# A change to a kernel

A Trainium2 kernel in raw Bass. Each change is traced through the code before it is run; then its result is given, and at the end why.

## The inputs

From the reference program:

~~~python
D_MODEL = 1024
BATCH = 1
SEQ = 128
DEPTH = 1
DEC_BATCH = 1
DEC_SEQ = 256
PAST_LEN = 128
GRID_W = 64
EPS = 1e-6
N_MOD = 6
A_HEADS = 8
A_HEAD_DIM = 64
A_V_DIM = 2 * A_HEAD_DIM
A_QK_W = A_HEADS * 2 * A_HEAD_DIM
A_V_W = A_HEADS * A_V_DIM
Q_BLOCK = 128
ROPE_BASE = 10000.0
S_INNER = 2 * D_MODEL
S_HEADDIM = 64
S_HEADS = S_INNER // S_HEADDIM
S_GROUPS = 4
S_HPG = S_HEADS // S_GROUPS
S_STATE = 128
S_CONV = 3
S_CHUNK = 128
S_CONV_CH = S_INNER + 2 * S_GROUPS * S_STATE
N_EXPERTS = 16
EC_FACTOR = 2
D_FF = 2 * D_MODEL
IN_SIZES = (A_QK_W, A_QK_W, A_V_W, S_INNER, S_CONV_CH, 2 * S_HEADS, 2 * D_MODEL)
IN_SPLIT = tuple(sum(IN_SIZES[:i + 1]) for i in range(len(IN_SIZES) - 1))
IN_WIDTH = sum(IN_SIZES)
kernel_name = 'hybrid_diffattn_ssd_ec_diffusion_step'
~~~

The reference program's inputs, by name, type and shape:

~~~text
x_prompt: float32 [1, 128, 1024]
x_sample: float32 [1, 256, 1024]
cache_k: float32 [1, 1, 128, 8, 128]
cache_v: float32 [1, 1, 128, 8, 128]
state_ssd: float32 [1, 1, 2, 32, 64, 128]
c: float32 [1, 1024]
c_ctx: float32 [1024]
w_ada: float32 [1, 1024, 6144]
b_ada: float32 [1, 6144]
g_pre_mix: float32 [1, 1024]
g_post_mix: float32 [1, 1024]
g_pre_ffn: float32 [1, 1024]
g_post_ffn: float32 [1, 1024]
w_in: float32 [1, 1024, 10304]
lam_q1: float32 [1, 64]
lam_k1: float32 [1, 64]
lam_q2: float32 [1, 64]
lam_k2: float32 [1, 64]
w_subln: float32 [1, 128]
conv_w: float32 [1, 3, 3072]
conv_b: float32 [1, 3072]
dt_bias: float32 [1, 2, 32]
a_log: float32 [1, 2, 32]
d_skip: float32 [1, 32]
w_ssd_norm: float32 [1, 2048]
w_o_attn: float32 [1, 1024, 1024]
w_o_ssd: float32 [1, 2048, 1024]
w_out: float32 [1, 1024, 1024]
w_router: float32 [1, 1024, 16]
w_gate: float32 [1, 16, 1024, 2048]
w_up: float32 [1, 16, 1024, 2048]
w_down: float32 [1, 16, 2048, 1024]
~~~

## The kernel

This version passes the check below. Parts that the changes do not touch are left out, as marked.

~~~python
import math
from contextlib import ExitStack
import numpy as np
import concourse.bass as bass
from concourse import mybir
F32 = mybir.dt.float32
U32 = mybir.dt.uint32
ALU = mybir.AluOpType
ACT = mybir.ActivationFunctionType
AX = mybir.AxisListType
P = 128
NT = 3
NTOK = NT * P
D = 1024
KT = D // P
EPS = 1e-6
CW = 512
A_HEADS, A_HD, A_VD = 8, 64, 128
# ... lines 19 to 55 left out
MIXER_CHUNKS = mixer_chunks()
# ... lines 57 to 123 left out
class Count:
    def __init__(self, eng, sem):
        self.eng, self.sem, self.n = eng, sem, 0
    def do(self, ins):
        self.n += 1
        return ins.then_inc(self.sem, 1)
    def settle(self):
        self.eng.wait_ge(self.sem, self.n)
def build(nc, t_in, t_out, consts, scratch):
    ctx = ExitStack()
    with ctx:
        arena = ctx.enter_context(nc.sbuf_tensor("arena", [P, 53184], F32))
        psum = ctx.enter_context(nc.psum_tensor("psum", [P, 8, 512], F32))
        sems = {}
        def sem(name):
            if name not in sems:
                sems[name] = ctx.enter_context(nc.semaphore(name))
            return sems[name]
        def at(kib, *shape):
            n = int(np.prod(shape))
            off = int(kib * 256)
            assert off + n <= 53184, (kib, shape)
            v = arena[:, off:off + n]
            if len(shape) == 1:
                return v
            names = "abcd"[:len(shape)]
            return v.rearrange(f"p ({' '.join(names)}) -> p {' '.join(names)}",
                               **{k: s for k, s in zip(names[1:], shape[1:])})
# ... lines 152 to 181 left out
        mergedT = at(122, KT, NTOK)
# ... lines 183 to 218 left out
        vT = at(162, 4, D)
# ... lines 220 to 232 left out
        x = at(110, NT, D)
# ... lines 234 to 247 left out
        y = at(134, NT, D)
# ... lines 249 to 252 left out
        idx_s, idx_p = at(154, NE * CAP_S), at(99, NE * CAP_P)
        x2T = at(146, KT, NTOK)
        xe0 = at(162, KT, GE, HALF)
        stage_s, stage_p = at(146, D), at(150, D)
        sq_out = at(166, D)
        ysq_out = at(162, 2, CW)
        h_sb = at(156, 2, 2 * P)
# ... lines 260 to 265 stand in the diff
        diag = at(203.75, 2, 4, P)
        yg = at(178, NT, D)
        mod_rows = at(89.25, 2, CW)
        weight_slot = {0: slots[0], 1: slots[1], 2: slots[2], 3: slots[3], "a": slots[4], "b": at(134, KT, CW),
                       "c": early_7, "d": at(153, KT, CW), "e": at(170, KT, CW)}
        last_sq = at(32, 2, NT, CW)
        mixer_w, expert_w, dt_cols = t_in["mixer_chunks"], t_in["expert_chunks"], t_in["dt_columns"]
        NM = len(MIXER_CHUNKS)
        chunk_no = {c[0]: n for n, c in enumerate(MIXER_CHUNKS)}
        chunk_slot = [c[4] for c in MIXER_CHUNKS]
        slot_load = [chunk_slot[:n].count(s_) for n, s_ in enumerate(chunk_slot)]
        last_in_slot = [max([m for m in range(n) if chunk_slot[m] == s_], default=None) for n, s_ in enumerate(chunk_slot)]
        AT = {}
# ... lines 279 to 294 left out
        TILES = (1, 2, 0)
        pieces = [("index", "s"), ("index", "p"), ("turn", 0), ("turn", 1), ("turn", 2)]
# ... lines 297 to 301 left out
        def y_sq(t, half):
            n = {0: 44, 1: 28, 2: 30}[t] + half
            return stat[:, n:n + 1]
# ... lines 305 to 322 left out
        def _(pe):
            n_p, n_x, n_f, n_t = [0], [0], [0], [0]
            x_ring = [4, 4, 0]
            AT["chunk_end"] = {}
            def p_written():
                pe.wait_ge(sem("p_free"), n_p[0])
            def x_written():
                pe.wait_ge(sem("x_free"), n_x[0])
            def p_bank(k=1):
                n = n_p[0]
                n_p[0] += k
                if n + k > 4:
                    pe.wait_ge(sem("p_free"), n + k - 4)
                return psum[:, n % 4] if k == 1 else None
            def p_done(mm):
                mm.then_inc(sem("p_ready"), 1)
            def x_bank():
                n = n_x[0]
                n_x[0] += 1
                first, size, since = x_ring
                if n - since >= size:
                    pe.wait_ge(sem("x_free"), n - size + 1)
                return psum[:, first + (n - since) % size]
            def x_ring_is(first, size):
                x_written()
                x_ring[:] = first, size, n_x[0]
            def x_done(mm):
                mm.then_inc(sem("x_ready"), 1)
            def chunk(*key):
                n = chunk_no[key]
                slot = chunk_slot[n]
                pe.wait_ge(sem(f"w_in_slot{slot}"), 16 * (slot_load[n] + 1))
                return weight_slot[slot]
            def chunk_used(key, signal="p_ready", value=None):
                AT["chunk_end"][chunk_no[key]] = (signal, n_p[0] if value is None else value)
            def cm_tile(key, ct):
                w = chunk(*key)
                b = p_bank()
# ... lines 361 to 363 left out
                p_done(mm)
                if ct == 3:
                    chunk_used(key)
            def tm_tile(key, t):
                w = chunk(*key)
                b = p_bank()
# ... lines 370 to 372 left out
                p_done(mm)
                if t == 2:
                    chunk_used(key)
            def ada(n, b):
                w = chunk("ada", n)
# ... lines 378 to 382 left out
            def ada_cm(j):
                pe.wait_ge(sem(ada_at[j][0]), ada_at[j][1])
                b = x_bank()
# ... lines 386 to 388 left out
                x_done(mm)
                AT["ada_x"].append(n_x[0])
            def first_ada(n):
                p_done(ada(n, p_bank()))
                chunk_used(("ada", n))
                ada_at.append(("p_free", n_p[0]))
            ada_at = []
            AT["ada_x"] = []
            def transposes(blocks):
                b = x_bank()
                at_ = 0
                for src in blocks:
                    rows, width = src.shape[0], int(np.prod(src.shape[1:]))
                    mm = pe.transpose(b[0:width, at_:at_ + rows], src, ident[0:rows, 0:rows])
# ... lines 403 to 426 left out
                    pe.wait_ge(sem("p_free"), first_n + ct - 3)
# ... lines 428 to 464 left out
            pe.wait_ge(sem("p_free"), dt_at)
# ... lines 466 to 530 left out
                        pe.wait_ge(sem("x_free"), btm_at)
# ... lines 532 to 557 left out
                        pe.wait_ge(sem("x_free"), hT1_at)
# ... lines 559 to 575 left out
            pe.wait_ge(sem("x_free"), cm_at[5])
# ... lines 577 to 583 left out
            pe.wait_ge(sem("x_free"), cm_at[10])
            for ct in range(4):
                pe.wait_ge(sem("p_free"), gs + ct + 1)
# ... lines 587 to 589 left out
            pe.wait_ge(sem("vector_sum"), 3)
            for ct in range(4):
                pe.wait_ge(sem("p_free"), gs + 4 + ct + 1)
# ... lines 593 to 596 left out
            pe.wait_ge(sem("vector_sum"), 4)
            for ct in range(4):
                pe.wait_ge(sem("p_free"), gs + 8 + ct + 1)
# ... lines 600 to 602 left out
            pe.wait_ge(sem("vector_sum"), 6)
# ... lines 604 to 606 left out
            pe.wait_ge(sem("vector_sum"), 7)
# ... lines 608 to 612 left out
            pe.wait_ge(sem("vector_sum"), 8)
# ... lines 614 to 642 left out
            AT["v0"] = n_p[0]
# ... lines 644 to 646 left out
            v0, v1w = chunk("v", 0), chunk("v", 1)
            def v_part(b, a, w):
                for k in range(4):
                    mm = pe.matmul(b[:, :], a[:, k, :], w[:, k, :], start=k == 0, stop=k == 3)
                return mm
            p_done(v_part(p_bank(), h1T[:, 0:4, P:2 * P], v0[:, 0:4]))
            p_done(v_part(p_bank(), h1T[:, 4:8, P:2 * P], v0[:, 4:8]))
            pe.wait_ge(sem("vector_sum"), 11)
            p_done(v_part(p_bank(), v_s1, v_t1))
            pe.wait_ge(sem("vector_sum"), 15)
            p_done(v_part(p_bank(), v_s3, v1w[:, 0:4]))
            fill("q", 0)
            p_done(v_part(p_bank(), v_s2, v_t2))
            fill("k", 0)
            pe.wait_ge(sem("vector_sum"), 16)
            p_done(v_part(p_bank(), h1T[:, 4:8, 2 * P:3 * P], v0[:, 4:8]))
            chunk_used(("v", 0))
            x_done(v_part(x_bank(), v_s4, v1w[:, 4:8]))
            chunk_used(("v", 1), "x_ready", n_x[0])
            AT["v"] = n_p[0]
            assert n_p[0] % 2 == 0
            AT["attn"] = n_p[0]
            pe.wait_ge(sem("p_free"), AT["v"])
# ... lines 670 to 673 left out
            def scores(i):
                h, t = pairs[i]
                k0, kn = (0, P) if t == 0 else (P, NTOK)
                n = n_p[0]
# ... lines 678 to 680 left out
                p_bank(2)
                for m in range(2):
                    r = slice(m * A_HD, (m + 1) * A_HD)
                    mm = pe.matmul(psum[:, (n + m) % 4, 0:kn], qT[r, h, t * P:(t + 1) * P],
                                   kT[r, h, k0:k0 + kn], start=True, stop=True)
                    p_done(mm)
            def out_of_attn(ct, ks):
                w = chunk("o_attn", ct // 4)
# ... lines 689 to 696 left out
            for i in range(NA + 2):
# ... lines 698 to 701 left out
                if 1 <= i <= NA:
# ... lines 703 to 705 left out
                    aT_at.append(n_x[0])
                if i in middle:
                    fill(*middle[i])
                if i == NA:
                    AT["attn_end"] = n_p[0]
                if i >= NA:
                    ct = i - NA
                    n = n_p[0]
                    p_bank()
                    o_bank[ct] = n % 4
                    pe.wait_ge(sem("x_free"), o_at[NA - 4])
                    out_of_attn(ct, range(KT - 1))
                if 1 <= i <= NA:
                    h, t = pairs[i - 1]
                    pe.wait_ge(sem("x_free"), aT_at[i - 1])
                    b = x_bank()
# ... lines 722 to 725 left out
                    x_done(mm)
                if 2 <= i <= NA + 1:
                    pe.wait_ge(sem("on_ready"), i - 1)
                    transposes([o_sb[:, (i - 2) % 4, :]])
                    o_at.append(n_x[0])
# ... lines 731 to 734 left out
            def spread(n):
                pe.wait_ge(sem("diag_ready"), 4 * (n + 1))
                b = x_bank()
                x_done(pe.matmul(b[:, :], ones, diag[:, n % 2].rearrange("p q r -> p (q r)"), start=True, stop=True))
            AT["oTa"] = n_x[0]
            AT["aT_last"] = aT_at[-1]
            x_ring_is(4, 4)
            for j in range(2):
                for ct in range(4 * j, 4 * j + 4):
                    if ct >= 2:
                        n = n_p[0]
                        p_bank()
# ... lines 747 to 750 left out
                    p_done(mm)
# ... lines 752 to 755 left out
            b = x_bank()
            x_done(pe.matmul(b[:, 0:2 * NE], ones, wr_bias.rearrange("p c e -> p (c e)"), start=True, stop=True))
            pe.wait_ge(sem("merged_ready"), 2 * KT)
            AT["w_out"] = []
            def x_to_cm(t, j):
                pe.wait_ge(sem("xnew_ready"), 2 * TILES.index(t) + j + 1)
                transposes([x[:, t, k * P:(k + 1) * P] for k in range(4 * j, 4 * j + 4)])
                x2_at[t, j] = n_x[0]
            def router(t):
                b = x_bank()
                for k in range(KT):
                    if k % 4 == 0:
                        pe.wait_ge(sem("x_free"), x2_at[t, k // 4])
                    mm = pe.matmul(b[:, 0:NE], x2T[:, k, t * P:(t + 1) * P], wr_scaled[:, min(t, 1), k, :],
                                   start=k == 0, stop=k == KT - 1)
                x_done(mm)
# ... lines 772 to 780 stand in the diff
                        between[k]()
                    mm = pe.matmul(b[:, :], mergedT[:, k, t * P:(t + 1) * P], w_o[:, k, :],
                                   start=k == 0, stop=k == KT - 1)
                p_done(mm)
# ... lines 785 to 800 stand in the diff
            def sample_part(b, q, k):
                for t in (1, 2):
# ... lines 803 to 811 stand in the diff
            pe.wait_ge(sem("idx_ready"), 1)
            b = x_bank()
            x_done(pe.matmul(b[:, 0:GE * CAP_S], ones[0:NE, :], idx0_s[0:NE, :], start=True, stop=True))
            x_to_cm(0, 0)
            x_to_cm(0, 1)
            router(0)
            AT["routed"] = n_x[0]
            ada_cm(11)
            pe.wait_ge(sem("yg_ready"), 6)
            pe.wait_ge(sem("S0_ready"), 2)
            first_bank = p_bank()
# ... lines 823 to 828 left out
            p_done(mm)
            b = p_bank()
            for q in range(4):
                mm = sample_part(b, q, 4 + q)
            p_done(mm)
            pe.wait_ge(sem("idx_ready"), 2)
            b = x_bank()
            x_done(pe.matmul(b[:, 0:GE * CAP_P], ones[0:NE, :], idx0_p[0:NE, :], start=True, stop=True))
            pe.wait_ge(sem("S0_ready"), 3)
            for half in range(2):
                b = p_bank() if half else x_bank()
# ... lines 840 to 842 left out
                (p_done if half else x_done)(mm)
            pe.wait_ge(sem("p_free"), n_p[0] - 1)
            first_half_at = n_x[0]
            pe.wait_ge(sem("x_free"), first_half_at)
            pe.wait_ge(sem("pads_zero"), 1)
            def piece(kind, n):
# ... lines 849 to 852 left out
                if kind == "index":
# ... lines 854 to 856 left out
                elif kind == "turn" and n < 2:
# ... lines 858 to 860 left out
                elif kind == "turn":
# ... lines 862 to 865 left out
                elif kind == "xe_s":
# ... lines 867 to 869 left out
                elif kind == "xe_p":
# ... lines 871 to 881 left out
            def combine(g, half):
# ... lines 883 to 888 left out
                for n, t in enumerate(TILES):
                    bank = combine_banks(g)[half][n]
                    cols_ = slice(half * CW, (half + 1) * CW)
                    if t:
                        mm = pe.matmul(psum[:, bank, :], Gt_s[:, g, (t - 1) * P:t * P], stage_s[:, cols_], start=not final, stop=True)
                    else:
                        mm = pe.matmul(psum[:, bank, :], Gt_p[:, g, :], stage_p[:, cols_], start=not final, stop=True)
                    mm.then_inc(sem("comb_ready"), 1)
            def first_expert():
# ... lines 898 to 904 left out
                for c in range(EC):
# ... lines 906 to 910 left out
                    elif c < 7:
                        pe.wait_ge(sem(f"ff_slot{c - 1}"), 16)
                        w = slots[c - 1]
                    elif c == 7:
                        pe.wait_ge(sem("ff_early7"), 16)
                        w = early_7
                    elif c < 10:
# ... lines 918 to 930 left out
                    for k in range(KT):
                        if c == 0:
                            w_k = early_0a[:, k] if k < 6 else early_0b[:, k - 6]
                        elif c == 8:
                            w_k = early_8a[:, k] if k < 6 else early_8b[:, k - 6]
                        elif c == 9:
# ... lines 937 to 1075 left out
        def _(sp):
            sp.dma_start(x_cm.rearrange("p k n -> p (k n)"), t_in["x_cm"]).then_inc(sem("x_in"), 16)
            sp.dma_start(vecs, t_in["vectors"]).then_inc(sem("vec_in"), 16)
            def used(*key):
                name, value = AT["chunk_end"][chunk_no[key]]
                sp.wait_ge(sem(name), value)
            def load_first(half, name):
                sp.dma_start(slots[0][:, 4 * half:4 * half + 4].rearrange("p k n -> p (k n)"),
                             mixer_w[chunk_no["x", 4], :, 4 * half * CW:4 * (half + 1) * CW]).then_inc(sem(name), 16)
            for n in range(NM - 1):
# ... lines 1086 to 1094 left out
                    sp.wait_ge(sem("x_ready"), AT["y_over"])
                elif n == chunk_no["v", 1]:
                    sp.wait_ge(sem("p_ready"), AT["s1_used"])
                    sp.wait_ge(sem("vector_sum"), 5)
                if m is not None:
                    name, value = AT["chunk_end"][m]
                    sp.wait_ge(sem(name), value)
                sp.dma_start(weight_slot[slot].rearrange("p k n -> p (k n)"), mixer_w[n]).then_inc(sem(f"w_in_slot{slot}"), 16)
# ... lines 1103 to 1131 left out
            sp.wait_ge(sem("x_ready"), AT["aT_last"])
# ... lines 1133 to 1150 left out
            sp.wait_ge(sem("x_free"), AT["routed"])
# ... lines 1152 to 1192 left out
        def _(pool):
# ... lines 1194 to 1198 left out
            def store(dst, src, waits):
                pool.wait_ge(sem(waits[0]), waits[1])
                n_store[0] += 1
                pool.dma_start(dst, src).then_inc(sem("stored"), 16)
            pool.wait_ge(sem("ms_ready"), 1)
            pool.tensor_tensor(stat[:, 0:3], stat[:, 4:7], stat[:, 40:43], ALU.pow).then_inc(sem("rstd_ready"), 1)
            pool.wait_ge(sem("x_free"), AT["csT"])
# ... lines 1206 to 1226 left out
                    pool.wait_ge(sem("x_ready"), AT["y"][u - 2])
# ... lines 1228 to 1245 left out
            pool.tensor_tensor(t1, b12, b11, ALU.subtract).then_inc(sem("pool_sum"), 1)
            n_b = slot_load[chunk_no["o_ssd", 3]] + 1
            pool.wait_ge(sem("w_in_slotb"), 16 * n_b)
            pool.wait_ge(sem("vector_sum"), 1)
            pool.tensor_tensor(weight_slot[2][:, 0:4], weight_slot[2][:, 0:4], weight_slot["b"][:, 0:4], ALU.add)\
                .then_inc(sem("pool_sum"), 1)
            pool.wait_ge(sem("p_ready"), AT["v0"] + 1)
# ... lines 1253 to 1262 left out
            pool.wait_ge(sem("p_ready"), AT["scores"][-1])
# ... lines 1264 to 1269 left out
            pool.wait_ge(sem("x_ready"), AT["routed"])
# ... lines 1271 to 1279 left out
        def _(act):
            n_p, n_t, n_c = [0], [0], [0]
            use_of_conv = []
            def p_take():
                n = n_p[0]
                n_p[0] += 1
                act.wait_ge(sem("p_ready"), n + 1)
                return psum[:, n % 4]
            def p_free(ins):
                return ins.then_inc(sem("p_free"), 1)
# ... lines 1290 to 1295 left out
            act.activation(cond_t[:, 0:16], vec_a[:, 80:96], ACT.Tanh, scale=0.5).then_inc(sem("cond_t"), 1)
# ... lines 1297 to 1302 left out
                    act.wait_ge(sem("x_ready"), AT["ada_x"][j - 2])
# ... lines 1304 to 1311 left out
            def conv_in(i, ch):
# ... lines 1313 to 1318 left out
                act.wait_ge(sem("p_free"), n_p[0])
# ... lines 1320 to 1326 left out
            def z_in(g, t):
                b = p_take()
                p_free(act.activation(zs2[:, g % 2, t, :], b[:, :], ACT.Copy, scale=0.5))
                return n_p[0]
            def z_tanh(g, t, n):
                act.wait_ge(sem("p_free"), n)
                t_write()
                act.activation(th, zs2[:, g % 2, t, :], ACT.Tanh).then_inc(sem("t_ready"), 1)
            def items(todo):
                prev = None
                for it in [*todo, None]:
# ... lines 1338 to 1342 left out
                    elif it and it[0] == "z":
                        nxt = (z_tanh, it[1], it[2], z_in(it[1], it[2]))
                    elif it:
                        b = p_take()
                        p_free(act.activation(gsT[:, it[1], :], b[:, 0:NTOK], ACT.Tanh, scale=0.5))
# ... lines 1348 to 1356 left out
            for q in range(2):
                rows = slice(64 * q, 64 * q + 64)
# ... lines 1359 to 1372 left out
            def distances(u):
                g, t = units[u]
                for d in range(2):
                    n = 2 * u + d
                    act.wait_ge(sem(f"cs_in{n % 4}"), 16 * (n // 4 + 1))
                    for h in range(S_HPG):
                        e_ = ebuf[:, n % 4, h, :]
                        last = act.activation(e_, e_, ACT.Identity, scale=-1.0,
                                              bias=cs[:, t, 32 * d + 8 * g + h:32 * d + 8 * g + h + 1])
                    last.then_inc(sem("d_ready"), 1)
            def decays(u):
# ... lines 1384 to 1386 left out
                act.activation(e_, e_, ACT.Exp, scale=-1.0).then_inc(sem("e_ready"), 1)
                act.wait_ge(sem("x_free"), AT["cb"][u])
                for h in range(S_HPG):
                    last = act.activation(ebuf[:, 2 * (u % 2) + 1, h, :], cbm[:, u % 2, 0, :], ACT.Copy,
                                          scale=dt[:, t, 8 * g + h:8 * g + h + 1])
# ... lines 1392 to 1397 left out
            for u, (g, t) in enumerate(units):
# ... lines 1399 to 1404 left out
                act.activation(junk, y1[:, u % 2, :], ACT.Square, accum_out=stat[:, 36 + u % 2:37 + u % 2]).then_inc(sem("ysq_ready"), 1)
            for dst in (v1, proj4, v5):
                if dst is v5:
                    act.wait_ge(sem("ssd_over"), 1)
                for ct in range(4):
                    b = p_take()
                    p_free(act.activation(dst[:, ct], b[:, 0:HT], ACT.Copy, scale=0.5))
            n_f, n_rope = [0], [0]
            def filled(kind, n):
# ... lines 1414 to 1429 left out
                elif kind == "ga":
                    last = act.activation(gaT[:, n, :], b[:, 0:NTOK], ACT.Tanh, scale=0.5)
                else:
                    act.wait_ge(sem("x_ready"), AT["ada_x"][n - 2])
                    last = act.activation(mod_rows[:, n % 2, :], b[:, :], ACT.Copy)
                last.then_inc(sem("f_free"), 1)
            act.wait_ge(sem("merged_ready"), KT)
# ... lines 1437 to 1439 left out
            n_p[0] = AT["v"]
            filled("q", 0)
            filled("k", 0)
            def exps(i):
# ... lines 1444 to 1447 left out
                for m in range(2):
                    b = p_take()
                    p_free(act.activation(prob[:, i % 2, m, 0:kn], b[:, 0:kn], ACT.Exp, scale=A_HD ** -0.5,
                                          bias=neg_max[:, i % 2, m:m + 1], accum_out=row_sum[:, i % 2, m:m + 1]))
# ... lines 1452 to 1455 left out
                if i in middle:
                    filled(*middle[i])
                if i in ending:
                    filled(*ending[i])
            for i in range(KT):
                b = p_take()
# ... lines 1462 to 1470 stand in the diff
                m = TILES.index(t)
                act.wait_ge(sem("xnew_ready"), 2 * m + 2)
                if m:
                    act.wait_ge(sem("xsq_ready"), m)
                act.activation(sq_out, x[:, t, :], ACT.Square, scale=D ** -0.5, accum_out=stat[:, 32 + t:33 + t])\
                   .then_inc(sem("xsq_ready"), 1)
            def l_exp(t):
# ... lines 1478 to 1488 stand in the diff
            y_square(0, 0)
            y_square(0, 1)
            b = p_take()
            p_free(act.activation(late_row, b[:, :], ACT.Copy))
            x_square(0)
            def to_experts(half, cnd, o, cap):
                b = p_take()
                n_ = GE * cap
                for q in range(4):
                    k = 4 * half + q
                    last = act.activation(xe0[:, k, :, o:o + cap], b[:, q * n_:(q + 1) * n_].rearrange("p (e c) -> p e c", c=cap),
                                          ACT.Identity, scale=aff2[:, k, cnd:cnd + 1], bias=aff2[:, KT + k, cnd:cnd + 1])
# ... lines 1501 to 1506 left out
            def diagonals(n):
# ... lines 1508 to 1510 left out
                for q in range(4):
                    act.activation(diag[:, n % 2, q, :], ident, ACT.Copy,
                                   scale=gpost[:, KT + 4 * j + q, cnd:cnd + 1]).then_inc(sem("diag2_ready"), 1)
            def staged(e, bank, width, c0, qs=(0, 1)):
                i = e % GE
                for q in qs:
                    for dst, lo in ((stage_s, 0), (stage_p, CAP_S)):
                        cp = act.activation(dst[CAP_S * i:CAP_S * (i + 1), c0 + q * width:c0 + (q + 1) * width],
# ... lines 1519 to 1546 left out
            for j in range(2):
                for n, t in enumerate(TILES):
                    act.wait_ge(sem("comb_ready"), done + 3 * j + n + 1)
                    of = psum[:, combine_banks(NE // GE - 1)[j][n], :]
                    act.activation(last_sq[:, j, t, :], of, ACT.Square, scale=D ** -0.5,
                                   accum_out=y_sq(t, j)).then_inc(sem("last_sq_ready"), 1)
        @block.vector
        def _(dve):
            c = Count(dve, sem("dve_step"))
            n_x, n_t, n_c = [0], [0], [0]
            x_ring = [4, 4, 0]
            z_at = {}
            def x_take():
                n = n_x[0]
                n_x[0] += 1
                dve.wait_ge(sem("x_ready"), n + 1)
                first, size, since = x_ring
                return psum[:, first + (n - since) % size]
            def x_free(ins):
                return ins.then_inc(sem("x_free"), 1)
            def link(ins):
                c.do(ins)
                c.settle()
            def x_settle():
                dve.wait_ge(sem("x_free"), n_x[0])
# ... lines 1572 to 1588 left out
            b = x_take()
            x_free(dve.tensor_scalar(stat[:, 4:7], b[:, 0:3], 1.0 / D, EPS, ALU.mult, ALU.add))
# ... lines 1591 to 1596 left out
            by_rstd = x_take()[:, 0:NTOK].unsqueeze(1).broadcast_to([P, 4, NTOK])
# ... lines 1598 to 1600 left out
            def ada_cm(s):
                j = ADA_ORDER[s]
                m4 = mod[:, 4 * j:4 * j + 4, :]
                b = x_take()
# ... lines 1605 to 1608 left out
            def affine(dst, sc, sh, gain, lo=0, n=KT):
                dve.scalar_tensor_tensor(dst[:, lo:lo + n, :], mod[:, sc + lo:sc + lo + n, :], 1.0,
                                         wide(vec_a[:, gain + lo:gain + lo + n], 2), ALU.add, ALU.mult)
                return dve.tensor_copy(dst[:, KT + lo:KT + lo + n, :], mod[:, sh + lo:sh + lo + n, :])
# ... lines 1613 to 1632 left out
            dve.wait_ge(sem("x_ready"), n_x[0])
# ... lines 1634 to 1702 left out
            dve.wait_ge(sem("x_ready"), n_x[0])
            dve.tensor_tensor(tmp_a, t_tot, cs, ALU.subtract).then_inc(sem("cs_ready"), 1)
# ... lines 1705 to 1815 left out
            dve.wait_ge(sem("p_free"), AT["gs"])
# ... lines 1817 to 1822 left out
            dve.wait_ge(sem("p_ready"), gs + 4)
            for half in range(2):
                ks = slice(4 * half, 4 * half + 4)
                dve.tensor_tensor(weight_slot[0][:, ks], weight_slot[0][:, ks], weight_slot[2][:, ks], ALU.subtract)\
                   .then_inc(sem("vector_sum"), 1)
            dve.wait_ge(sem("w_in_slotb"), 16 * (slot_load[chunk_no["o_ssd", 3]] + 1))
            dve.wait_ge(sem("vector_sum"), 2)
            dve.tensor_tensor(weight_slot[2][:, 4:8], weight_slot[2][:, 4:8], weight_slot["b"][:, 4:8], ALU.add)\
               .then_inc(sem("vector_sum"), 1)
            dve.wait_ge(sem("pool_sum"), 1)
            dve.tensor_tensor(b12, b22, b12, ALU.subtract).then_inc(sem("vector_sum"), 1)
            dve.tensor_tensor(t2, b22, t1, ALU.subtract).then_inc(sem("vector_sum"), 1)
            dve.tensor_tensor(slots[4], weight_slot["b"], weight_slot[0], ALU.subtract).then_inc(sem("vector_sum"), 1)
            for i in range(4):
                dve.wait_ge(sem("p_free"), gs + 4 + i + 1)
                link(dve.tensor_tensor(proj4[:, i], proj4[:, i], v1[:, i], ALU.add))
                merge(i, 0, proj4[:, i])
            dve.wait_ge(sem("p_ready"), gs + 8)
            dve.wait_ge(sem("vector_sum"), 5)
            dve.tensor_tensor(b21, b21, t2, ALU.subtract).then_inc(sem("vector_sum"), 1)
            dve.wait_ge(sem("vector_sum"), 6)
            dve.tensor_tensor(weight_slot[1], weight_slot[1], slots[4], ALU.subtract).then_inc(sem("vector_sum"), 1)
            dve.wait_ge(sem("p_free"), gs + 12)
            for i in range(4):
# ... lines 1847 to 1852 left out
                c.do(dve.tensor_tensor(v5[:, i], v5[:, i], v1[:, i], ALU.add))
                merge(4 + i, HT, c22[:, i % 2])
            for i in range(4):
# ... lines 1856 to 1859 left out
                merge(4 + i, 0, proj4[:, i]).then_inc(sem("merged_ready"), 1)
            c.settle()
            for i in range(4):
# ... lines 1863 to 1865 left out
                merge(i, HT, v5[:, i]).then_inc(sem("merged_ready"), 1)
            x_ring[:] = 5, 3, n_x[0]
            n_rope = [0]
            def rope(kind, h):
                i = n_rope[0]
                n_rope[0] += 1
                dst = qT[:, h, P:NTOK] if kind == "q" else kT[:, h, 2 * P:4 * P]
                dve.wait_ge(sem("partner_ready"), i + 1)
                c.do(dve.tensor_tensor(dst, rope_raw[:, i % 2, :], cos_t, ALU.mult))
                c.do(dve.tensor_tensor(rope_tmp, rope_partner[:, i % 2, :], sin_t, ALU.mult))
                c.settle()
                dve.tensor_tensor(dst, dst, rope_tmp, ALU.add).then_inc(sem("rope_done"), 1)
# ... lines 1878 to 1880 left out
            def row_maxima(i):
                n = AT["scores"][i]
                dve.wait_ge(sem("p_ready"), n + 2)
# ... lines 1884 to 1887 left out
            def mix(j):
                n = keys(j)
                dve.wait_ge(sem("p_free"), AT["scores"][j] + 2)
                link(dve.reciprocal(inv_sum[:, j % 2, :], row_sum[:, j % 2, :]))
                c.do(dve.tensor_tensor(inv_sum[:, j % 2, 1:2], inv_sum[:, j % 2, 1:2], lam_t[:, 4:5], ALU.mult))
# ... lines 1893 to 1895 left out
            def v_token(n):
                dve.wait_ge(sem("p_ready"), AT["v0"] + n + 1)
                return psum[:, (AT["v0"] + n) % 4]
            def v_sum(n, dst, a, b):
                dve.tensor_tensor(dst, a, b, ALU.add if n == 11 else ALU.subtract).then_inc(sem("vector_sum"), 1)
            v0, v1w = weight_slot[2], weight_slot[3]
            a11, a12 = h1T[:, 0:4, P:2 * P], h1T[:, 4:8, P:2 * P]
            a21, a22 = h1T[:, 0:4, 2 * P:NTOK], h1T[:, 4:8, 2 * P:NTOK]
            c11, c12 = [vT[:, 2, j * CW:(j + 1) * CW] for j in range(2)]
            c21, c22v = [vT[:, 3, j * CW:(j + 1) * CW] for j in range(2)]
            for key in (("v", 0), ("v", 1)):
                n = chunk_no[key]
                dve.wait_ge(sem(f"w_in_slot{chunk_slot[n]}"), 16 * (slot_load[n] + 1))
            v_sum(9, v_t1, v1w[:, 0:4], v0[:, 0:4])
            dve.wait_ge(sem("vector_sum"), 9)
# ... lines 1911 to 1913 left out
            dve.wait_ge(sem("vector_sum"), 12)
            v_sum(13, v_s2, a22, v_s3)
            dve.wait_ge(sem("vector_sum"), 13)
# ... lines 1917 to 1919 left out
            dve.wait_ge(sem("p_free"), AT["v0"] + 2)
            dve.tensor_copy(c12, v_token(2)[:, :]).then_inc(sem("p_free"), 1)
            dve.wait_ge(sem("p_free"), AT["v0"] + 3)
            dve.tensor_tensor(c11, v_token(3)[:, :], c12, ALU.add).then_inc(sem("p_free"), 1)
            v_sum(16, v0[:, 4:8], v0[:, 4:8], v_t2)
            dve.tensor_copy(c22v, v_token(4)[:, :]).then_inc(sem("p_free"), 1)
            dve.tensor_copy(c21, v_token(5)[:, :]).then_inc(sem("p_free"), 1)
            rope("q", 0)
            dve.tensor_tensor(c12, v_token(6)[:, :], c12, ALU.add).then_inc(sem("p_free"), 1)
            dve.wait_ge(sem("p_free"), AT["v0"] + 7)
            link(dve.tensor_tensor(c21, c21, c12, ALU.add))
            c.do(dve.tensor_tensor(c12, c12, c22v, ALU.add))
            link(dve.tensor_tensor(c22v, c22v, c21, ALU.add))
            rope("k", 0)
            dve.tensor_tensor(c21, v_token(7)[:, :], c21, ALU.add).then_inc(sem("p_free"), 1)
            b = x_take()
            x_free(dve.tensor_tensor(c12, b[:, :], c12, ALU.add))
            row_maxima(0)
            for i in range(NA + 2):
                if i + 1 < NA:
                    row_maxima(i + 1)
                if 1 <= i <= NA:
                    j = i - 1
                    b = x_take()
# ... lines 1944 to 1946 left out
                if 1 <= i <= NA:
                    j = i - 1
                    b = x_take()
# ... lines 1950 to 1953 left out
                    dve.tensor_tensor_reduce(out=o_junk, in0=o_sb[:, j % 4, :], in1=o_sb[:, j % 4, :],
                                             scale=1.0 / A_VD, scalar=EPS, op0=ALU.mult, op1=ALU.add,
                                             accum_out=stat[:, 16 + j % 4:17 + j % 4]).then_inc(sem("oms_ready"), 1)
                if 2 <= i <= NA + 1:
                    h, t = divmod(i - 2, NT)
                    b = x_take()
# ... lines 1960 to 1971 left out
            x_ring[:] = 4, 4, n_x[0]
# ... lines 1973 to 1975 left out
            for cnd in range(2):
                c.do(dve.tensor_tensor(wr_scaled[:, cnd], wr, wide(aff2[:, 0:KT, cnd], NE), ALU.mult))
                c.do(dve.tensor_tensor(wr_shift[:, cnd], wr, wide(aff2[:, KT:2 * KT, cnd], NE), ALU.mult))
            c.settle()
# ... lines 1980 to 1983 left out
                                      None, ALU.mult).then_inc(sem("diag_ready"), 1)
            def merge(i):
                dve.wait_ge(sem("p_free"), AT["attn_end"] + i + 1)
                tv = proj_tmp[:, i % 2, :]
                link(dve.scalar_tensor_tensor(tv, gaT[:, i, :], 1.0, tv, ALU.add, ALU.mult))
                dve.tensor_tensor(mergedT[:, i, :], mergedT[:, i, :], tv, ALU.add).then_inc(sem("merged_ready"), 1)
# ... lines 1990 to 1998 stand in the diff
                    if not half:
                        diagonals(n + 2)
# ... lines 2001 to 2025 stand in the diff
                                             ALU.mult, ALU.add).then_inc(sem("xnew_ready"), 1)
            def x_mean(t):
                dve.wait_ge(sem("xsq_ready"), TILES.index(t) + 1)
                dve.tensor_scalar(stat[:, 4 + t:5 + t], stat[:, 32 + t:33 + t], EPS, None, ALU.add).then_inc(sem("ms3_ready"), 1)
            def x_turned(t, j):
                b = x_take()
                x_free(dve.tensor_copy(x2T[:, 4 * j:4 * j + 4, t * P:(t + 1) * P], b[:, :].rearrange("p (k n) -> p k n", n=P)))
            def logits(t):
                dve.wait_ge(sem("pow_done"), pw[0] + 2 * TILES.index(t) + 2)
                b = x_take()
                x_free(dve.scalar_tensor_tensor(lg[:, t, :], b[:, 0:NE], stat[:, t:t + 1], l_bias[:, min(t, 1), :], ALU.mult, ALU.add))
                x_settle()
                link(dve.tensor_reduce(l_max[:, t:t + 1], lg[:, t, :], AX.X, ALU.max))
                dve.tensor_scalar(lg[:, t, :], lg[:, t, :], l_max[:, t:t + 1], None, ALU.subtract).then_inc(sem("lgm_ready"), 1)
            def affinity(t):
                dve.wait_ge(sem("lge_ready"), TILES.index(t) + 1)
# ... lines 2042 to 2044 left out
                a_ = affT[0:NE, lo:lo + n]
                m8 = mx8[0:NE, o + 8 * r:o + 8 * r + 8]
                link(dve.max(m8, a_))
                link(dve.max_index(idx_u[0:NE, o + 8 * r:o + 8 * r + 8], m8, a_))
                if more:
                    link(dve.match_replace(a_, m8, a_, -1.0))
            def columns(dst, experts, o, cap):
# ... lines 2052 to 2074 stand in the diff
            x_free(dve.tensor_copy(affT[0:NE, P:NTOK], b[0:NE, 0:2 * P]))
            x_settle()
            for r in range(4):
                best(P, 2 * P, CAP_P, r, r < 3)
            link(dve.tensor_copy(idx_f[0:NE, CAP_P:CAP], idx_u[0:NE, CAP_P:CAP]))
            columns(idx0_s, GE, CAP_P, CAP_S)
            y_mean(0)
            gated(0, 1)
            x_new(0)
            b = x_take()
# ... lines 2085 to 2089 left out
            x_turned(0, 0)
            x_turned(0, 1)
            x_mean(0)
            logits(0)
            ada_cm(11)
            affinity(0)
            b = x_take()
# ... lines 2097 to 2102 left out
            b = x_take()
# ... lines 2104 to 2107 left out
            b = x_take()
# ... lines 2109 to 2120 left out
            def piece(kind, n):
# ... lines 2122 to 2124 left out
                if kind == "index" and n == "s":
# ... lines 2126 to 2132 left out
                elif kind == "index":
# ... lines 2134 to 2137 left out
                elif kind == "turn" and n < 2:
                    last = dve.tensor_copy(Gt_s[:, 2 * n:2 * n + 2, :].rearrange("p j t -> p (j t)"), b[:, :])
                elif kind == "turn":
                    last = dve.tensor_copy(Gt_p.rearrange("p j t -> p (j t)"), b[:, :])
                elif kind == "xe_s":
                    last = dve.tensor_scalar(xeT[:, n, :, 0:CAP_S], b[:, 0:(NE - GE) * CAP_S].rearrange("p (e c) -> p e c", c=CAP_S),
                                             aff2[:, n, 1:2], aff2[:, KT + n, 1:2], ALU.mult, ALU.add)
                elif kind == "xe_p":
# ... lines 2146 to 2150 left out
                else:
                    last = dve.tensor_copy(Gb[:, n // 2, (n % 2) * CW:(n % 2 + 1) * CW], b[:, :])
# ... lines 2153 to 2156 left out
            def combined(g, half):
                for n, t in enumerate(TILES):
# ... lines 2159 to 2210 left out
            def times_gate(n, half):
                t, cols_ = TILES[n], slice(half * CW, (half + 1) * CW)
# ... lines 2213 to 2267 left out
~~~

## The check

Each version is built for the chip and then run in the instruction-level simulator with its race detector on. The run must end, and the outputs must be finite and agree with the reference within bounds. A version can fail by a data race, a semaphore race, a deadlock, NaN or inf, wrong values, a read of memory that it has not written, or a refusal by the build. The simulator fills memory that was never written with NaN and refuses most reads of bytes that still belong to an earlier tile.

## Change 1, to the kernel above

~~~diff
--- before.py
+++ after.py
@@ -260,6 +260,10 @@
         sg = at(158, 2, 2 * P)
         h_wide, sg_wide = at(156, CW), at(158, CW)
         late_row = at(160, CW)
+        w_t1, w_t2, w_t3 = at(146, 4, CW), at(154, 4, CW), at(162, 4, CW)
+        w_s3, w_s1 = at(134, 4, P), at(136, 4, P)
+        m11, m12 = mergedT[:, 0:4, 2 * P:NTOK], mergedT[:, 4:8, 2 * P:NTOK]
+        m21, m22 = mergedT[:, 0:4, P:2 * P], mergedT[:, 4:8, P:2 * P]
         Gb = at(170, 2, D)
         xeT = at(178, KT, NE - GE, CAP)
         Gt_p, Gt_s = at(196, 4, P), at(198, 4, 2 * P)
@@ -772,9 +776,6 @@
             x2_at = {}
             def mixer_out(t, j, between={}):
                 w_o = chunk("out", j)
-                n = 2 * TILES.index(t) + j
-                if n >= 4:
-                    pe.wait_ge(sem("yg_ready"), n - 3)
                 b = p_bank()
                 for k in range(KT):
                     if k in between:
@@ -785,16 +786,24 @@
                 AT["w_out"].append(n_p[0])
                 if t == TILES[-1]:
                     chunk_used(("out", j))
-            mixer_out(1, 0)
-            mixer_out(1, 1)
-            mixer_out(2, 0)
-            x_to_cm(1, 0)
-            x_to_cm(1, 1)
-            mixer_out(2, 1)
-            router(1)
-            def turn_sample():
-                x_to_cm(2, 0)
-                x_to_cm(2, 1)
+            AT["w0"] = n_p[0]
+            w0, w1 = chunk("out", 0), chunk("out", 1)
+            p_done(v_part(p_bank(), m11, w0[:, 0:4]))
+            pe.wait_ge(sem("vector_sum"), 20)
+            p_done(v_part(p_bank(), w_s3, w_t3))
+            p_done(v_part(p_bank(), m12, w0[:, 4:8]))
+            pe.wait_ge(sem("vector_sum"), 21)
+            p_done(v_part(p_bank(), w_s1, w_t1))
+            pe.wait_ge(sem("vector_sum"), 22)
+            p_done(v_part(p_bank(), w_s3, w_t2))
+            pe.wait_ge(sem("vector_sum"), 23)
+            p_done(v_part(p_bank(), m22, w_t1))
+            pe.wait_ge(sem("vector_sum"), 24)
+            x_done(v_part(x_bank(), w_s1, w1[:, 4:8]))
+            AT["w_x"] = n_x[0]
+            def turn(t):
+                x_to_cm(t, 0)
+                x_to_cm(t, 1)
             def sample_affinity():
                 pe.wait_ge(sem("affin_ready"), 2)
                 transposes([affin[:, 1, :], affin[:, 2, :]])
@@ -803,9 +812,9 @@
                     mm = pe.matmul(b[:, q * P:(q + 1) * P], x[:, t, k * P:(k + 1) * P], S0_s[:, t - 1, :],
                                    start=t == 1, stop=t == 2)
                 return mm
-            mixer_out(0, 0, {2: turn_sample, 6: lambda: router(2)})
-            mixer_out(0, 1, {2: sample_affinity})
-            pe.wait_ge(sem("yg_ready"), 3)
+            mixer_out(0, 0, {3: lambda: turn(1), 6: lambda: turn(2)})
+            router(1)
+            mixer_out(0, 1, {2: lambda: router(2), 7: sample_affinity})
             p_done(ada(11, p_bank()))
             chunk_used(("ada", 11))
             ada_at.append(("p_free", n_p[0]))
@@ -1462,9 +1471,12 @@
                 if i >= 2:
                     act.wait_ge(sem("merged_ready"), KT + i - 1)
                 p_free(act.activation(proj_tmp[:, i % 2, :], b[:, 0:NTOK], ACT.Copy, scale=0.5))
+            def y_square_of(t, j, signal, value):
+                act.wait_ge(sem(signal), value)
+                act.activation(ysq_out[:, j, :], y[:, t, j * CW:(j + 1) * CW], ACT.Square, scale=D ** -0.5,
+                               accum_out=y_sq(t, j)).then_inc(sem("ysq_done"), 1)
             def y_square(t, j):
-                if t != TILES[0]:
-                    act.wait_ge(sem("p_free"), n_p[0] - 1)
+                act.wait_ge(sem("p_free"), n_p[0])
                 b = p_take()
                 p_free(act.activation(ysq_out[:, j, :], b[:, :], ACT.Square, scale=D ** -0.5, accum_out=y_sq(t, j)))
             def x_square(t):
@@ -1478,11 +1490,12 @@
                 act.wait_ge(sem("lgm_ready"), TILES.index(t) + 1)
                 act.activation(lg[:, t, :], lg[:, t, :], ACT.Exp, accum_out=l_sum[:, t:t + 1]).then_inc(sem("lge_ready"), 1)
             act.wait_ge(sem("x_free"), AT["oTa"])
-            y_square(1, 0)
-            y_square(1, 1)
+            y_square_of(2, 0, "p_free", AT["w0"] + 3)
+            y_square_of(1, 1, "vector_sum", 25)
+            y_square_of(1, 0, "p_free", AT["w0"] + 6)
+            n_p[0] = AT["w0"] + 6
+            y_square_of(2, 1, "x_free", AT["w_x"])
             x_square(1)
-            y_square(2, 0)
-            y_square(2, 1)
             x_square(2)
             l_exp(1)
             l_exp(2)
@@ -1990,9 +2003,24 @@
             dve.wait_ge(sem("stored"), 32 * S_GROUPS + 16 + 16 * (P // 16))
             diagonals(0)
             diagonals(1)
+            def w_sum(n, dst, a, b):
+                dve.tensor_tensor(dst, a, b, ALU.add if n in (21, 25) else ALU.subtract).then_inc(sem("vector_sum"), 1)
+            w0, w1 = weight_slot[chunk_slot[chunk_no["out", 0]]], weight_slot[chunk_slot[chunk_no["out", 1]]]
             for half in range(2):
                 for i in range(4 * half, 4 * half + 4):
                     merge(i)
+                    if i == 4:
+                        for j in range(2):
+                            n = chunk_no["out", j]
+                            dve.wait_ge(sem(f"w_in_slot{chunk_slot[n]}"), 16 * (slot_load[n] + 1))
+                        w_sum(17, w_t1, w1[:, 0:4], w0[:, 0:4])
+                    elif i == 5:
+                        dve.wait_ge(sem("vector_sum"), 17)
+                        w_sum(18, w_t2, w1[:, 4:8], w_t1)
+                    elif i == 6:
+                        w_sum(19, w_t3, w1[:, 4:8], w1[:, 0:4])
+                        dve.wait_ge(sem("merged_ready"), KT + 7)
+                        w_sum(20, w_s3, m11, m21)
                 for n in (2 * half, 2 * half + 1):
                     b = x_take()
                     x_free(dve.tensor_copy(Gb[:, n // 2, (n % 2) * CW:(n % 2 + 1) * CW], b[:, :]))
@@ -2001,25 +2029,31 @@
             b = x_take()
             x_free(dve.tensor_copy(l_bias, b[:, 0:2 * NE].rearrange("p (c e) -> p c e", e=NE)))
             dve.wait_ge(sem("merged_ready"), 2 * KT)
+            w_sum(21, w_s1, m21, m22)
             x_settle()
             dve.memset(lam_t[:, 6:7], 0.0).then_inc(sem("attn_over"), 1)
             dve.wait_ge(sem("x_again"), 32)
+            def sample_gated(t, j, n):
+                dve.wait_ge(sem("ysq_done"), n)
+                cols_ = slice(j * CW, (j + 1) * CW)
+                dve.tensor_tensor(y[:, t, cols_], y[:, t, cols_], Gb[:, 1, cols_], ALU.mult).then_inc(sem("yg_ready"), 1)
             def gated(t, j):
-                n = 2 * TILES.index(t) + j
-                at_ = AT["w_out"][n]
+                at_ = AT["w_out"][j]
                 dve.wait_ge(sem("p_free"), at_)
                 cols_ = slice(j * CW, (j + 1) * CW)
                 dve.tensor_tensor(y[:, t, cols_], psum[:, (at_ - 1) % 4], Gb[:, min(t, 1), cols_], ALU.mult)\
                    .then_inc(sem("yg_ready"), 1)
             def y_mean(t):
-                m = TILES.index(t)
-                dve.wait_ge(sem("p_free"), AT["w_out"][2 * m + 1])
+                if t:
+                    dve.wait_ge(sem("ysq_done"), 2 + t)
+                else:
+                    dve.wait_ge(sem("p_free"), AT["w_out"][1])
                 dve.tensor_scalar(stat[:, 24 + t:25 + t], y_sq(t, 0), EPS, y_sq(t, 1), ALU.add, ALU.add)\
                    .then_inc(sem("ms2_ready"), 1)
             def x_new(t):
                 m = TILES.index(t)
                 dve.wait_ge(sem("pow_done"), pw[0] + 2 * m + 1)
-                dve.wait_ge(sem("yg_ready"), 2 * m + 2)
+                dve.wait_ge(sem("yg_ready"), (3, 4, 6)[m])
                 for j in range(2):
                     cols_ = slice(j * CW, (j + 1) * CW)
                     dve.scalar_tensor_tensor(x[:, t, cols_], y[:, t, cols_], stat[:, 20 + t:21 + t], x[:, t, cols_],
@@ -2052,23 +2086,47 @@
                 iv = idx_f[0:NE, o:o + cap].unsqueeze(1).broadcast_to([NE, experts, cap])
                 dve.tensor_tensor(dst[0:NE, :].rearrange("p (e c) -> p e c", c=cap), iv,
                                   wide(ident[0:NE, 0:experts], cap), ALU.mult).then_inc(sem("idx_ready"), 1)
-            gated(1, 0)
-            gated(1, 1)
+            def w_token(n):
+                dve.wait_ge(sem("p_ready"), AT["w0"] + n + 1)
+                return psum[:, (AT["w0"] + n) % 4]
+            c21, c22w = [y[:, 1, j * CW:(j + 1) * CW] for j in range(2)]
+            c11, c12 = [y[:, 2, j * CW:(j + 1) * CW] for j in range(2)]
+            dve.wait_ge(sem("p_free"), AT["w0"])
+            dve.tensor_copy(c12, w_token(0)[:, :]).then_inc(sem("p_free"), 1)
+            dve.tensor_copy(c21, w_token(1)[:, :]).then_inc(sem("p_free"), 1)
+            w_sum(22, w_s3, m22, w_s3)
+            dve.wait_ge(sem("p_free"), AT["w0"] + 1)
+            dve.tensor_tensor(c11, w_token(2)[:, :], c12, ALU.add).then_inc(sem("p_free"), 1)
+            dve.tensor_copy(c22w, w_token(3)[:, :]).then_inc(sem("p_free"), 1)
+            w_sum(23, w_t1, w0[:, 4:8], w_t2)
+            dve.wait_ge(sem("vector_sum"), 22)
+            w_sum(24, w_s1, m12, w_s3)
+            sample_gated(2, 0, 1)
+            dve.tensor_tensor(c12, w_token(4)[:, :], c12, ALU.add).then_inc(sem("p_free"), 1)
+            dve.wait_ge(sem("p_free"), AT["w0"] + 5)
+            link(dve.tensor_tensor(c21, c21, c12, ALU.add))
+            c.do(dve.tensor_tensor(c12, c12, c22w, ALU.add))
+            c.settle()
+            w_sum(25, c22w, c22w, c21)
+            dve.tensor_tensor(c21, w_token(5)[:, :], c21, ALU.add).then_inc(sem("p_free"), 1)
+            sample_gated(1, 1, 2)
+            sample_gated(1, 0, 3)
             y_mean(1)
+            b = x_take()
+            x_free(dve.tensor_tensor(c12, b[:, :], c12, ALU.add))
             x_new(1)
-            gated(2, 0)
+            sample_gated(2, 1, 4)
+            y_mean(2)
             x_mean(1)
             x_turned(1, 0)
             x_turned(1, 1)
-            gated(2, 1)
-            y_mean(2)
             x_new(2)
+            x_turned(2, 0)
+            x_turned(2, 1)
             logits(1)
             x_mean(2)
+            logits(2)
             affinity(1)
-            x_turned(2, 0)
-            x_turned(2, 1)
-            logits(2)
             affinity(2)
             gated(0, 0)
             b = x_take()
~~~

### Trace

1. The diff, hunk by hunk.
 - Layout: adds `w_t1/w_t2/w_t3` at KiB 146/154/162 (8 KiB each), `w_s3`, `w_s1` at 134 and 136 (2 KiB each), and four views of `mergedT`.
 - PE: drops the `yg_ready` waits in `mixer_out` and before `ada(11)`. Tiles 1 and 2 now come from six p-bank products and one x-bank product, gated by `vector_sum` 20 to 24. `turn(1)`, `turn(2)`, `router(1)`, `router(2)` and `sample_affinity` move.
 - ACT: `y_square_of` reads `y` from SBUF and increments the new `ysq_done`. `y_square` waits on `p_free`.
 - DVE: `w_sum` 17 to 25, `w_token`, `sample_gated`, new `yg_ready` thresholds, and a new order of the routing work.

2. Algebra. Let A11=m11, A12=m12 (tile 2), A21=m21, A22=m22 (tile 1), B11=w0[0:4], B21=w0[4:8], B12=w1[0:4], B22=w1[4:8].
 - Sums: T1=B12-B11, T2=B22-T1, T3=B22-B12, S3=A11-A21, S1=A21+A22. No. 22 makes A22-S3=S2, no. 23 makes B21-T2, and no. 24 makes A12-S2=S4.
 - Products: P1=A11B11, P7=S3T3, P2=A12B21, P5=S1T1, P6=S2T2, -P4=A22(B21-T2), P3=S4B22.
 - DVE: c11=P2+P1. c12=P1+P6, c21=P7+c12, c12+=P5, c22=P5+c21, c21+=-P4, c12+=P3. These are Winograd's four outputs. `c11, c12` are `y[:, 2]` and `c21, c22w` are `y[:, 1]`, which match the row blocks. The `ALU.add if n in (21, 25)` choice agrees. The values are right.

3. When are the operands ready?
 - At i=6, `merged_ready` KT+7 = 15: eight earlier increments (4+4 in the merges with `HT`) plus merges 0 to 6. So chunks 0 to 3 of `mergedT` have landed for S3. S1 follows the wait for 2*KT.
 - No. 18 waits for 17. No. 19 reads weights only, and both `w_in_slot` waits precede 17.
 - PE waits for 20 before S3·T3, for 21 before S1·T1, and for 22, 23, 24 before the last three. It waited for `merged_ready` 2*KT before P1.

4. In-place overwrites. No. 22 writes `w_s3` after `w_token(1)`, so PE has read S3. No. 23 writes `w_t1` after `w_token(3)`, so S1·T1 is over. No. 24 writes `w_s1` after the same token and waits for 22. The RAW of no. 23 on `w_t2` is covered: PE waited for `vector_sum` 20 before the product whose `p_ready` DVE consumed.

5. DVE reads of its own results.
 - c11 waits `p_free` w0+1 for c12. The sum into c21 waits w0+5, which covers the copies of tokens 1 and 3 and the new c12, and is linked. The next add is settled before no. 25.
 - No. 25 reads c21 and the next instruction writes c21 with no wait. Is this WAR a race? The Trainium skill (VectorE page) says the next op does not start until the pipe empties unless it is not held; the fault it measures is read-after-write. The PSUM page calls this queue strict FIFO. This pair only overwrites after an earlier elementwise read, a case that neither page measures.
 - `sample_gated(1, 1, 2)` reads c22w after `ysq_done` 2, and ACT got there through `vector_sum` 25. `sample_gated(1, 0, 3)` goes through `p_free` w0+6, `(2, 0, 1)` through w0+3, `(2, 1, 4)` through `x_free` `w_x`. Each RAW is fenced, and each square reads `y` before the gate multiplies it.

6. p banks. Tokens w0..w0+5 are freed by DVE and w0+6, w0+7 by ACT. DVE waits `p_free` w0 first, and ACT's `y_square(0,0)` waits w0+6, so the increments of the two engines do not mix.
 - PE token w0+6 waits w0+3 and takes the bank of token w0+2, which DVE has read. Token w0+7 waits w0+4. Token w0+8 (`ada(11)`) waits w0+5 and takes the bank of token w0+4.
 - ACT frees w0+6 and w0+7 before `gated(0, j)` reads those banks. Can PE overwrite them, with the removed waits gone? Their next users are w0+10 and w0+11, and PE first executes `pe.wait_ge(sem("yg_ready"), 6)`. Closed by that line, since `gated(0,0)` and `gated(0,1)` are the fifth and sixth increments.
 - `gated` waits for ACT's `p_free`, so ACT and DVE do not read one bank together.

7. x ring. PE order after the bias product: P3, tile 1 halves 0 and 1, tile 2 halves 0 and 1, router 1, router 2, sample affinity. DVE order: c12 add, `x_turned(1,*)`, `x_turned(2,*)`, `logits(1)`, `logits(2)`, then the `affT` copy. They match. `AT["w_x"]` is set right after that product.

8. `yg_ready` and `ysq_done`. ACT order is (2,0), (1,1), (1,0), (2,1), giving 1 to 4. `y_mean(1)` waits 2+1=3 and `y_mean(2)` waits 4. Gates: 1=(2,0), 2=(1,1), 3=(1,0), 4=(2,1), 5 and 6 for tile 0. Thresholds (3, 4, 6) fit.

9. Deadlock?
 - PE in `mixer_out(0, 0)` at k=3 waits for `x_new(1)`, which needs P3, already issued. At k=6 it waits for `x_new(2)`: DVE needs `x_turned(1,*)` first, and those transposes are already issued. DVE also needs `pow_done` +3, whose forerunner +2 comes from `x_mean(1)`, now before `x_new(2)`.
 - `x_mean(1)` needs ACT `x_square(1)`, which follows `y_square_of(2,1)`, whose `x_free` came before `x_new(1)`.
 - `logits(2)` needs router 2 at k=2 of the second product. k=7 needs `affin_ready` 2, which needs `l_exp(2)`, before ACT's `y_square(0,0)`. No cycle. The Pool power loop is left out; ms2 and ms3 still arrive in tile order.
 - At i=4 DVE waits for the `out` weights. If their slots held attention weights, PE must reach ct=7, whose bank needs `p_free` attn_end+4. ACT's item 3 needs only merge 1. No block.

10. Scratch on ACT. `ysq_out` (162 to 166) lies on `w_t3`. The first write waits `p_free` w0+3, after S3·T3. Half 0 is rewritten by (1,0) after `p_free` w0+6, behind DVE's wait for `ysq_done` 1. Half 1 is rewritten by (2,1) after `x_free` `w_x`, behind the wait for 2. Tile 0's squares follow `xnew_ready` 2 and 4, behind `ysq_done` 3 and 4.

11. Other overlaps.
 - `w_s3`, `w_s1` lie on `y[:, 0]` (134 to 138). `gated(0,*)` writes there only after `mixer_out(0,*)`, later on PE than all seven products.
 - `x2T` (146 to 158) lies on `w_t1` and part of `w_t2`. Its first write follows `turn(1)`, after their last PE reads.
 - `vT` (162 to 178) lies on `w_t3`, written after merge 6. That token was issued after the attention products, past `x_ring_is(4, 4)`.
 - The `out` weights cannot sit in slots b or d: the earlier version wrote `x2T` (146 to 158) while they were still read.
 - Homes of `gaT`, `proj_tmp`, `wr_scaled` and the `o_attn` slots are left out. The t buffers are written from merge 4 on, `w_s3` after merge 6, earlier than those bytes were first touched before. This cannot be settled here.

12. Legality. 128x128 by 128x512 products fill one 2 KiB bank, each with its own start. Each DVE op has at most one PSUM input. Step 5 again on one point: the WAR is left without a wait for no. 25; the same c22v pattern also stands in the v stage, which has its own add reading c22v and next writing it.

13. Weighing. No printed line yields a fault. The riskiest new accesses are the early writes of `w_t1`/`w_t2` during the attention merges, whose neighbours are partly unseen. Among printed ones it is the bank freed before `gated(0, j)`, closed by `yg_ready` 6. A pass is expected, with a race at those scratch bytes as the main alternative.

Verdict before the run: it passes the check (chance of passing: 77 in 100).

### Result

The version passed the check.

## Why change 1 passed

A near version failed with a data race:

~~~text
RaceCondition: Single-core race (core 0)
READ(arena) without proper synchronization with prior op WRITE(arena) which is DVE instruction #984, but this READ is only synchronized with DVE instructions through #978.
Prior Instruction I-8226 : DVE TensorCopy wait:S[x_ready]>=184 out=[dt.float32@arena_set+37632:[[53184, 128], [384, 4], [1, 128]]] in=[dt.float32@psum_set+2560:[[4096, 128], [1, 512]]]  update:S[x_free]++1
[cut]
~~~

From that version to this one:

~~~diff
--- before.py
+++ after.py
@@ -2122,10 +2122,10 @@
             x_turned(1, 1)
             x_new(2)
+            x_turned(2, 0)
+            x_turned(2, 1)
             logits(1)
             x_mean(2)
+            logits(2)
             affinity(1)
-            x_turned(2, 0)
-            x_turned(2, 1)
-            logits(2)
             affinity(2)
             gated(0, 0)
~~~

The place that breaks most easily is the hand-over of `x2T` through the shared x ring. PE and DVE each count tokens by their own program order, so the order of `x_bank()` calls must equal the order of `x_take()` calls. PE runs `turn(1)` and `turn(2)` inside `mixer_out(0, 0, ...)`, then `router(1)`, `router(2)`, `sample_affinity`. DVE takes `x_turned(1, *)`, `x_turned(2, *)`, `logits(1)`, `logits(2)`, then the `affT` copy.

The near version put `logits(1)` before `x_turned(2, 0)`. `logits(1)` then took the token of tile 2's first transposes, and its `x_free` met the count `x2_at[2, 0]`, on which `router(2)` waits.

The message fits. The write steps `[384, 4], [1, 128]` from element 37632; `x2T` starts at 146*256 = 37376, so the offset 256 is tile 2, k = 0, which is `x_turned(2, 0)`. It waits for `x_ready` 184, the token after the one `logits(1)` took. The unnamed READ is likely `router(2)`, and #978 likely the `x_free` of `logits(1)`.

The rule comes from the code: a wait on this counting semaphore orders a read after a write only when the count it names reaches the increment that belongs to the write's token. The two `x_turned(2, *)` lines before `logits(1)` keep that true.

The trace in hindsight. The forecast was right. Step 7 decided it: it lists both x-ring orders and finds them equal, the property that the near version lacked. Step 13 ranked other accesses as riskiest, though.

Step 3 is false in "(4+4 in the merges with `HT`)". Four of the eight early `merged_ready` increments come from `merge(4 + i, 0, proj4[:, i])` and four from `merge(i, HT, v5[:, i])`; the total of 8 and the threshold 15 stand.

Steps 9 and 11 rested in part on left-out lines: the Pool power loop, and the homes of `gaT`, `proj_tmp`, `wr_scaled` and the `o_attn` slots. The pass settles these for the simulator; of the write-after-read on `c21` in step 5 it shows only that this pair was not reported. It settles nothing about the chip.

To carry over. When a change reorders transposes and products that share one counted bank ring, list the producer's bank calls and the consumer's takes side by side. A swapped take releases a wait meant for another token.
